# A change to a kernel

A Trainium2 kernel in Tile for eight cores. Each change is traced through the code before it is run; then its result is given, and at the end why.

## The inputs

From the reference program:

~~~python
D_MODEL = 1024
BATCH = 1
SEQ = 1024
DEPTH = 1
N_META = 16
CHUNK = 64
PAD_FRONT = CHUNK - N_META
N_BRANCH = 3
BRANCH_WIDTH = D_MODEL
NORM_EPS = 1e-6
DT_MIN = 0.001
DT_MAX = 0.1
SSD_HEAD_DIM = 64
SSD_HEADS = BRANCH_WIDTH // SSD_HEAD_DIM
SSD_WIDTH = SSD_HEADS * SSD_HEAD_DIM
SSD_GROUPS = 2
SSD_STATE = 128
SSD_CONV = 4
SSD_XBC = SSD_WIDTH + 2 * SSD_GROUPS * SSD_STATE
SC_WIDTH = BRANCH_WIDTH
SC_CONV = 3
DN_HEAD_DIM = 128
DN_HEADS = BRANCH_WIDTH // DN_HEAD_DIM
DN_WIDTH = DN_HEADS * DN_HEAD_DIM
DN_CONV = 4
IN_SIZES = (
    SSD_WIDTH,
    SSD_XBC,
    SSD_HEADS,
    SC_WIDTH,
    SC_WIDTH,
    SC_WIDTH,
    SC_WIDTH,
    3 * DN_WIDTH,
    DN_WIDTH,
    DN_HEADS,
    DN_HEADS,
    N_BRANCH * D_MODEL,
)
IN_WIDTH = sum(IN_SIZES)
kernel_name = "hybrid_ssd_shortconv_gdn_block"
_first_inputs = setup_float32
_narrow_inputs = setup_float32
~~~

The reference program's inputs, by name, type and shape, before any split over the cores:

~~~text
x: bfloat16 [1, 1024, 1024]
meta_tokens: bfloat16 [16, 1024]
norm_pre: bfloat16 [1, 1024]
norm_post: bfloat16 [1, 1024]
w_in: bfloat16 [1, 1024, 13856]
ssd_conv_w: bfloat16 [1, 4, 1536]
ssd_conv_b: bfloat16 [1, 1536]
ssd_dt_bias: bfloat16 [1, 16]
ssd_a_log: bfloat16 [1, 16]
ssd_d: bfloat16 [1, 16]
ssd_norm: bfloat16 [1, 1024]
sc_conv_w: bfloat16 [1, 3, 1024]
dn_conv_w: bfloat16 [1, 4, 3072]
dn_dt_bias: bfloat16 [1, 8]
dn_a_log: bfloat16 [1, 8]
dn_norm: bfloat16 [1, 128]
w_branch: bfloat16 [1, 3, 1024, 1024]
w_out: bfloat16 [1, 1024, 1024]
~~~

## The kernel

This version passes the check below. Parts that the changes do not touch are left out, as marked.

~~~python
import ml_dtypes
import numpy as np
from concourse import bass, mybir
F32 = mybir.dt.float32
BF = mybir.dt.bfloat16
ACT = mybir.ActivationFunctionType
OP = mybir.AluOpType
GROUPS = [list(range(8))]
C = 104
NC_ = 5
PT = C * NC_
OWN = PT // 8
HB = 4 * OWN
D = 1024
EPS = 1e-6
NCH = 2 * NC_
LEVELS = [1, 2, 4, 8, 16, 32, 64]
OFF = dict(z=0, x=1024, B=2048, C=2304, dt=2560, scb=2576, scc=3600, sch=4624, scg=5648,
           q=6672, k=7696, v=8720, dnz=9744, b=10768, a=10776, gate=10784)
def input_shard_spec():
    return {}
def _consts():
# ... lines 23 to 25 left out
    lev = []
# ... lines 27 to 29 left out
    lev = np.stack(lev, axis=1).astype(np.float32)
# ... lines 31 to 36 left out
def kernel(tc, ins, outs):
# ... lines 38 to 48 left out
    pid = nc.sync.partition_id()
# ... lines 50 to 53 left out
    with tc.sbuf_pool(name="big", bufs=1) as big, tc.sbuf_pool(name="cst", bufs=1) as cst, \
            tc.sbuf_pool(name="wk", bufs=2) as wk, \
            tc.psum_pool(name="psA", bufs=2) as psA, tc.psum_pool(name="psG", bufs=4) as psG:
        def ctile(shape, dt, name):
            return cst.tile(shape, dt, name=name)
        def pg(shape, dt=F32):
            return psG.tile(shape, dt, name="g", tag="g")
        XG, WB0, WB1, WB2, WO, SM = 16384, 33024, 49408, 65792, 82176, 98560
        def btile(shape, dt, name, off):
            return big.tile(shape, dt, name=name, offset=off)
# ... lines 64 to 68 left out
        ident = ctile([128, 128], BF, "ident")
# ... lines 70 to 83 left out
        slots.update({nm: 2048 * i for i, nm in enumerate(("scc", "sch", "scb", "scg", "g0", "g1", "g2"))})
        def load_w(nm, col, after=None):
            wt[nm] = btile([128, 8, 128], BF, f"w_{nm}", slots[nm])
            if after is not None:
                nc.vector.tensor_copy(wt[nm][:, 0, 0:1], after)
            nc.sync.dma_start(out=wt[nm][:], in_=w_in[0, :, bass.ds(col, 128)].rearrange("(k p) c -> p k c", p=128))
        for nm in ("k", "q"):
# ... lines 91 to 94 left out
        nrow = 0
        for nm, src, col in (("k", "dn_conv_w", pid * 128 + 1024), ("q", "dn_conv_w", pid * 128),
                             ("v", "dn_conv_w", pid * 128 + 2048), ("x", "ssd_conv_w", pid * 128),
                             ("B", "ssd_conv_w", grp * 128 + 1024), ("C", "ssd_conv_w", grp * 128 + 1280),
                             ("s", "sc_conv_w", pid * 128)):
            kk = 3 if nm == "s" else 4
            row[nm] = [nrow, kk]
            nc.sync.dma_start(out=cwr[nrow:nrow + kk, :], in_=ins[src][0, :, bass.ds(col, 128)])
            nrow += kk
            if nm in ("x", "B", "C"):
                nc.sync.dma_start(out=cwr[nrow:nrow + 1, :], in_=ins["ssd_conv_b"][0:1, bass.ds(col, 128)])
                nrow += 1
                row[nm][1] += 1
        onesb = ctile([128, 128], BF, "onesb")
        nc.vector.memset(onesb[:], 1.0)
        onesf = ctile([C, 128], F32, "onesf")
        nc.vector.memset(onesf[:], 1.0)
        ones = ctile([128, HB], BF, "ones")
        nc.vector.memset(ones[:], 1.0)
        mhalf = ctile([128, 2, OWN], F32, "mhalf")
        nc.gpsimd.memset(mhalf[:], -0.5)
        R96 = ctile([96, C], BF, "R96")
        nc.gpsimd.memset(R96[:], 0.0)
        nc.gpsimd.tensor_scalar(mt[:], mt[:], flag[:, 0:1], 1.0, OP.mult, OP.mult)
        nc.vector.tensor_scalar(xa[:], xa[:], flag[:, 1:2], None, OP.mult)
        nc.vector.tensor_tensor(xo[0][0:16, :], mt[:], xa[:], OP.add)
        xg = [btile([128, 8, 8, OWN], BF, f"xg{p}", XG + 8320 * p) for p in range(2)]
        xs = [ctile([128, 8, OWN], BF, f"xs{p}") for p in range(2)]
        with tc.collective(replica_groups=GROUPS, shared_outs=[xg[0][:], xg[1][:]], sems=2) as cc:
            for p in range(2):
                xn = btile([OWN, D], BF, f"xn{p}", WO + 4096 + 2048 * p)
                ss = wk.tile([OWN, 1], F32, name="ssx", tag="ssx")
                nc.scalar.activation(xn[:], xo[p][:], ACT.Square, accum_out=ss[:])
                nc.vector.tensor_scalar(ss[:], ss[:], 1.0 / D, EPS, OP.mult, OP.add)
                rs = wk.tile([OWN, 1], F32, name="rsx", tag="rsx")
                nc.gpsimd.tensor_tensor(rs[:], ss[:], mhalf[0:OWN, 0, 0:1], OP.pow)
                nc.vector.tensor_scalar(xn[:], xo[p][:], rs[:], None, OP.mult)
                pt = pg([128, 8, OWN + 1], BF)
                for k in range(8):
                    nc.tensor.transpose(pt[:, k, 0:OWN], xn[:, 128 * k:128 * k + 128], ident[0:OWN, 0:OWN])
                nc.vector.tensor_tensor(xs[p][:], pt[:, :, 0:OWN],
                                        gpre[:].unsqueeze(2).to_broadcast([128, 8, OWN]), OP.mult)
                cc.remote_dma_broadcast_einops(xg[p][:].rearrange("p r k t -> p r (k t)"),
                                               xs[p][:].rearrange("p k t -> p (k t)"),
                                               remote_sem=cc.sems[p], repeat="R p c -> S p R c")
                cc.wait_inc(cc.sems[p], 16, acquire=[xg[p][:]])
        pw = psA.tile([128, 512], F32, name="pa", tag="pa")
        for i in range(16):
            nc.tensor.matmul(pw[:], lhsT=onesb[:], rhs=xs[0][:].rearrange("p k t -> p (k t)")[:, 0:512],
                             start=True, stop=True)
        load_w("v", pid * 128 + OFF["v"], xs[1][:, 0, 0:1])
        wsm = ctile([128, 8, 128], BF, "wsm")
        nc.gpsimd.memset(wsm[:], 0.0)
        for c0, col, n in ((0, pid * 2 + OFF["dt"], 2), (2, pid + OFF["a"], 1), (3, pid + OFF["b"], 1)):
            nc.sync.dma_start(out=wsm[:, :, c0:c0 + n],
                              in_=w_in[0, :, bass.ds(col, n)].rearrange("(k p) c -> p k c", p=128))
        identf = ctile([128, 128], F32, "identf")
        m2 = ctile([C, 2, C], BF, "m2")
        lev = ctile([C, len(LEVELS), C], BF, "lev")
        sel = ctile([96, 30], BF, "sel")
        tri = ctile([C, C], F32, "tri")
        load_w("x", pid * 128 + OFF["x"])
        bias3 = ctile([128, 3], BF, "bias3")
        alog3 = ctile([128, 3], BF, "alog3")
        for t, sname, dname in ((bias3, "ssd_dt_bias", "dn_dt_bias"), (alog3, "ssd_a_log", "dn_a_log")):
            nc.sync.dma_start(out=t[:, 0:2], in_=ins[sname][0:1, bass.ds(pid * 2, 2)].to_broadcast([128, 2]))
            nc.sync.dma_start(out=t[:, 2:3], in_=ins[dname][0:1, bass.ds(pid, 1)].to_broadcast([128, 1]))
        nc.sync.dma_start(out=identf[:], in_=t_identf[:, :])
        nc.sync.dma_start(out=tri[:], in_=t_tri[:, :])
# ... lines 164 to 176 left out
        for nm in ("dnz", "z"):
            load_w(nm, pid * 128 + OFF[nm])
        npost = ctile([128, D], BF, "npost")
        nc.sync.dma_start(out=npost[:], in_=ins["norm_post"][0:1, :].to_broadcast([128, D]))
        nc.gpsimd.tensor_scalar(npost[:], npost[:], 0.5, 1.0, OP.mult, OP.mult)
        wb = [None] * 3
        def load_big(nm, src, off):
            t = btile([128, 8, D], BF, nm, off)
            for hf in range(4):
                nc.sync.dma_start(out=t[:, 2 * hf:2 * hf + 2, :],
                                  in_=src[256 * hf:256 * hf + 256, :].rearrange("(k p) c -> p k c", p=128))
            return t
        def load_wb(n, off):
            wb[n] = load_big(f"wb{n}", ins["w_branch"][0, n], off)
        load_wb(1, WB1)
        load_wb(0, WB0)
        load_wb(2, WB2)
        wo = load_big("wo", ins["w_out"][0], WO)
        pcw = pg([128, 32], BF)
        nc.tensor.transpose(pcw[:], cwr[:], ident[0:32, 0:32])
        cwf = ctile([128, 32], F32, "cwf")
        nc.vector.tensor_scalar(cwf[:], pcw[:], 0.5, None, OP.mult)
        dg = {}
        for nm, (r0, kk) in row.items():
            t = ctile([128, kk, 128], BF, f"dg_{nm}")
            for k in range(kk):
                nc.vector.tensor_scalar(t[:, k, :], ident[:], cwf[:, r0 + k:r0 + k + 1], None, OP.mult)
            dg[nm] = t
        def pa():
            return psA.tile([128, HB], F32, name="pa", tag="pa")
        def proj(nm, p):
            ps = [pa(), pa()]
            w = wsm if nm == "sm" else wt[nm]
            for k in range(8):
                for h in range(2):
                    nc.tensor.matmul(ps[h][:], lhsT=w[:, k, :], rhs=xg[p][:, 4 * h:4 * h + 4, k, :],
                                     start=k == 0, stop=k == 7)
            return ps
        hist = {}
        halo = {}
        def newhist(nm):
            hl = 2 if nm == "s" else 3
            t = wk.tile([128, 3 + HB], BF, name="hist", tag="hist", bufs=6)
            if nm not in halo:
                halo[nm] = ctile([128, 3], BF, f"halo_{nm}")
                nc.vector.memset(halo[nm][:], 0.0)
            nc.gpsimd.tensor_copy(t[:, 0:hl], halo[nm][:, 0:hl])
            hist[nm] = t
            return t[:, hl:hl + HB]
        def sethalo(nm):
            hl = 2 if nm == "s" else 3
            nc.gpsimd.tensor_copy(halo[nm][:, 0:hl], hist[nm][:, HB:HB + hl])
        kq = ctile([128, 2, 2 * PT], BF, "kq")
        post = {"k": kq[:, 0, :], "q": kq[:, 1, :]}
        for nm in ("v", "x", "B", "C"):
            post[nm] = ctile([128, 2 * PT], BF, f"p_{nm}")[:]
        def conv(nm, hs):
            hl = 2 if nm == "s" else 3
            ps = [pa(), pa()]
            kk = row[nm][1]
            for k in range(kk):
                for h in range(2):
                    nc.tensor.matmul(ps[h][:], lhsT=dg[nm][:, k, :], rhs=hs[h][:, k:k + HB] if k <= hl else ones[:],
                                     start=k == 0, stop=k == kk - 1)
            return ps
        def silu(o, ps, scale):
            th = wk.tile([128, HB], BF, name="th", tag="th", bufs=3)
            nc.scalar.activation(th[:], ps[:], ACT.Tanh, scale=scale)
            nc.vector.scalar_tensor_tensor(o, th[:], 1.0, ps[:], OP.add, OP.mult)
        def convproj(nm, p):
            ps = proj(nm, p)
            hs = []
            for h in range(2):
                nc.scalar.activation(newhist(nm), ps[h][:], ACT.Copy)
                sethalo(nm)
                hs.append(hist[nm])
            def second():
                pc = conv(nm, hs)
                for h in range(2):
                    t0 = p * PT + h * HB
                    silu(post[nm][:, t0:t0 + HB], pc[h], 1.0)
            return second
        zz = {}
        def zproj(nm, p):
            ps = proj(nm, p)
            zz[nm] = wk.tile([128, PT], BF, name=f"zz_{nm}", tag=f"zz_{nm}", bufs=1)
            for h in range(2):
                silu(zz[nm][:, h * HB:h * HB + HB], ps[h], 0.5)
        yb = {nm: [ctile([128, PT], BF, f"y_{nm}{p}") for p in range(2)] for nm in ("ssd", "dn")}
        gs = [None, None]
        def newgs(p):
            gs[p] = wk.tile([128, 8, 4, OWN], BF, name="gs", tag="gs", bufs=1)
        def gates(n, p):
            ps = proj(f"g{n}", p)
            for h in range(2):
                nc.scalar.activation(gs[p][:, 4 * h:4 * h + 4, n, :], ps[h][:].rearrange("p (r t) -> p r t", t=OWN),
                                     ACT.Tanh, scale=0.5)
        def scproj(p):
            csb, bsb, hs = [], [], []
            def scc():
                ps = proj("scc", p)
                for h in range(2):
                    t = wk.tile([128, HB], BF, name="csb", tag="csb")
                    nc.scalar.activation(t[:], ps[h][:], ACT.Copy)
                    csb.append(t)
            def sch():
                ps = proj("sch", p)
                for h in range(2):
                    nc.vector.tensor_tensor(newhist("s"), ps[h][:], csb[h][:], OP.mult)
                    sethalo("s")
                    hs.append(hist["s"])
            def scb():
                ps = proj("scb", p)
                for h in range(2):
                    t = wk.tile([128, HB], BF, name="bsb", tag="bsb")
                    nc.scalar.activation(t[:], ps[h][:], ACT.Copy)
                    bsb.append(t)
            def scs():
                pc = conv("s", hs)
                for h in range(2):
                    nc.vector.tensor_tensor(csb[h][:], pc[h][:], bsb[h][:], OP.mult)
            def scg():
                ps = proj("scg", p)
                for h in range(2):
                    silu(bsb[h][:], ps[h], 0.5)
                    nc.gpsimd.tensor_tensor(gs[p][:, 4 * h:4 * h + 4, 3, :],
                                            csb[h][:].rearrange("p (r t) -> p r t", t=OWN),
                                            bsb[h][:].rearrange("p (r t) -> p r t", t=OWN), OP.mult)
            return [scc, sch, scb, scs, scg]
        rkk = [ctile([C, NC_, 2], F32, f"rkk{p}") for p in range(2)]
        nrm = [ctile([C, NC_, 2], F32, f"nrm{p}") for p in range(2)]
        s2 = [ctile([C, NC_, 2], F32, f"s2{p}") for p in range(2)]
        br = [ctile([C, NC_], F32, f"br{p}") for p in range(2)]
        br2 = [ctile([C, NC_], F32, f"br2{p}") for p in range(2)]
        ek = [ctile([C, NC_], F32, f"ek{p}") for p in range(2)]
        ec = [ctile([C, NC_], F32, f"ec{p}") for p in range(2)]
        dt2 = [ctile([C, NC_, 2], F32, f"dt2{p}") for p in range(2)]
        def prep(p):
            tl = slice(p * PT, (p + 1) * PT)
            cs = slice(p * NC_, (p + 1) * NC_)
            sq = btile([128, 2, PT], BF, f"sq{p}", SM + 4160)
            nc.gpsimd.tensor_tensor(sq[:], kq[:, :, tl], kq[:, :, tl], OP.mult)
            ps = pg([C, NC_, 2])
            for c in range(NC_):
                t0 = c * C
                for i in range(2):
                    nc.tensor.matmul(ps[:, c, i:i + 1], lhsT=sq[:, i, t0:t0 + C], rhs=onesb[:, 0:1],
                                     start=True, stop=True, skip_group_check=True)
            nc.vector.tensor_scalar(s2[p][:], ps[:], EPS, None, OP.add)
            s2f = s2[p][:].rearrange("p c i -> p (c i)")
            nc.gpsimd.tensor_tensor(rkk[p][:].rearrange("p c i -> p (c i)"), s2f, mhalf[0:C, 0, 0:10], OP.pow)
            nc.vector.tensor_tensor(nrm[p][:], s2[p][:], rkk[p][:], OP.mult)
            rk = rkk[p][:, :, 0]
            nc.gpsimd.tensor_tensor(br[p][:], beta[:, cs], rk, OP.mult)
            nc.gpsimd.tensor_tensor(br2[p][:], br[p][:], rk, OP.mult)
            nc.gpsimd.tensor_tensor(ek[p][:], erem[:, cs, 2], rk, OP.mult)
            nc.vector.tensor_scalar(ec[p][:], s2[p][:, :, 1], 128.0 * EPS, None, OP.mult)
            nc.gpsimd.tensor_copy(dt2[p][:], sp[:, cs, 0:2])
        S = {}
        st = {}
        def chunk_prep(p, c):
            g = p * NC_ + c
            t0 = g * C
            tl = slice(t0, t0 + C)
            d = st[g] = {}
            pt = pg([C, 4, 128], BF)
            for i, nm in enumerate(("k", "v", "x", "B")):
                nc.tensor.transpose(pt[:, i, :], post[nm][:, tl], ident[:])
            R2 = wk.tile([C, 256], BF, name="R2", tag="R2", bufs=5)
            kd = wk.tile([C, 128], BF, name="kd", tag="kd", bufs=5)
            xc = wk.tile([C, 2, 64], BF, name="xc", tag="xc", bufs=5)
            xd = wk.tile([C, 2, 64], BF, name="xd", tag="xd", bufs=5)
            bt = wk.tile([C, 128], BF, name="bt", tag="bt", bufs=5)
            nc.vector.tensor_scalar(R2[:, 0:128], pt[:, 1, :], nrm[p][:, c, 0:1], None, OP.mult)
            nc.scalar.activation(R2[:, 128:256], pt[:, 0, :], ACT.Copy, scale=necg[:, g:g + 1])
            nc.scalar.activation(kd[:], pt[:, 0, :], ACT.Copy, scale=ek[p][:, c:c + 1])
            nc.vector.tensor_tensor(xc[:], pt[:, 2, :].rearrange("p (h e) -> p h e", h=2),
                                    dt2[p][:, c, :].unsqueeze(2).to_broadcast([C, 2, 64]), OP.mult)
            nc.scalar.activation(bt[:], pt[:, 3, :], ACT.Copy)
            nc.gpsimd.tensor_tensor(xd[:], xc[:], erem[:, g, 0:2].unsqueeze(2).to_broadcast([C, 2, 64]), OP.mult)
            pb = pg([128, 3, C])
            for i in range(3):
                nc.tensor.matmul(pb[:, i, :], lhsT=sel[:, 3 * g + i:3 * g + i + 1].to_broadcast([96, 128]), rhs=R96[:], start=i == 0, stop=False,
                                 skip_group_check=True)
            ea = wk.tile([128, 3, C], BF, name="ea", tag="ea", bufs=2)
            nc.scalar.activation(ea[:], pb[:], ACT.Exp)
            nc.tensor.matmul(pb[0:C], lhsT=ident[0:C, 0:C], rhs=m2[:, 1, :].unsqueeze(1).to_broadcast([C, 3, C]),
                             start=False, stop=True, skip_group_check=True)
            dec = wk.tile([C, 3, C], BF, name="dec", tag="dec", bufs=2)
            for i in range(3):
                nc.scalar.activation(dec[:, i, :], pb[0:C, i, :], ACT.Exp, bias=ncum[:, g, i:i + 1])
            qe = wk.tile([128, C], BF, name="qe", tag="qe", bufs=5)
            nc.gpsimd.tensor_tensor(qe[:], post["q"][:, tl], ea[:, 2, :], OP.mult)
            ce = wk.tile([128, 2, C], BF, name="ce", tag="ce", bufs=5)
            nc.gpsimd.tensor_tensor(ce[:], post["C"][:, tl].unsqueeze(1).to_broadcast([128, 2, C]), ea[:, 0:2, :], OP.mult)
            dm = wk.tile([C, C], BF, name="dm", tag="dm", bufs=2)
            nc.gpsimd.tensor_tensor(dm[:], dec[:, 2, :], m2[:, 0, :], OP.mult)
            pk = pg([C, 3, C])
            nc.tensor.matmul(pk[:, 0:2, :], lhsT=post["k"][:, tl], rhs=kq[:, :, tl], start=True, stop=True)
            nc.tensor.matmul(pk[:, 2, :], lhsT=post["B"][:, tl], rhs=post["C"][:, tl], start=True, stop=True)
            LT = wk.tile([C, C], BF, name="LT", tag="LT", bufs=5)
            QK = wk.tile([C, C], BF, name="QK", tag="QK", bufs=5)
            nc.vector.scalar_tensor_tensor(LT[:], pk[:, 0, :], br2[p][:, c:c + 1], dm[:], OP.mult, OP.mult)
            nc.vector.scalar_tensor_tensor(QK[:], pk[:, 1, :], rkk[p][:, c, 0:1], dec[:, 2, :], OP.mult, OP.mult)
            ml = wk.tile([C, 2, C], BF, name="ml", tag="ml", bufs=5)
            nc.vector.tensor_tensor(ml[:], dec[:, 0:2, :], pk[:, 2, :].unsqueeze(1).to_broadcast([C, 2, C]), OP.mult)
            d.update(R2=R2, kd=kd, xc=xc, xd=xd, bt=bt, qe=qe, ce=ce, LT=LT, QK=QK, ml=ml)
        def inverse(gs):
            n = len(gs)
            X = XT = None
            for i, b in enumerate(LEVELS):
                lastl = i == len(LEVELS) - 1
                pT = pg([C, n, C])
                for j, g in enumerate(gs):
                    nc.tensor.matmul(pT[:, j, :], lhsT=st[g]["LT"][:], rhs=ident[0:C, 0:C] if X is None else X[:, j, :],
                                     start=j == 0, stop=False, skip_group_check=True)
                    nc.tensor.matmul(pT[:, j, :], lhsT=ident[0:C, 0:C], rhs=ident[0:C, 0:C],
                                     start=False, stop=True, skip_group_check=True)
                T = wk.tile([C, n, C], BF, name="T", tag="T", bufs=3)
                nc.vector.tensor_tensor(T[:], pT[:], lev[:, i, :].unsqueeze(1).to_broadcast([C, n, C]), OP.mult)
                pXT = pg([C, n, C])
                for j, g in enumerate(gs):
                    nc.tensor.matmul(pXT[:, j, :], lhsT=T[:, j, :], rhs=ident[0:C, 0:C] if X is None else XT[:, j, :],
                                     start=True, stop=True, skip_group_check=True)
                if X is None:
                    Xn = T
                elif not lastl:
                    pX = pg([C, n, C])
                    for j, g in enumerate(gs):
                        nc.tensor.matmul(pX[:, j, :], lhsT=XT[:, j, :], rhs=T[:, j, :],
                                         start=True, stop=True, skip_group_check=True)
                    Xn = wk.tile([C, n, C], BF, name="X", tag="X", bufs=3)
                    nc.vector.tensor_copy(Xn[:], pX[:])
                XTn = wk.tile([C, n, C], BF, name="XT", tag="XT", bufs=4)
                nc.scalar.activation(XTn[:], pXT[:], ACT.Copy)
                X, XT = Xn, XTn
            for j, g in enumerate(gs):
                st[g]["XT"] = XT[:, j, :]
        def chunk_gdn(p, c):
            g = p * NC_ + c
            t0 = g * C
            d = st[g]
            pu = pg([C, 256])
            nc.tensor.matmul(pu[:], lhsT=d["XT"], rhs=d["R2"][:], start=True, stop=True)
            uw = wk.tile([C, 256], BF, name="uw", tag="uw", bufs=4)
            nc.vector.tensor_scalar(uw[:], pu[:], br[p][:, c:c + 1], None, OP.mult)
            pgp = pg([128, 256])
            nc.tensor.matmul(pgp[:, 0:128], lhsT=uw[:, 128:256], rhs=d["kd"][:], start=True, stop=True)
            nc.tensor.matmul(pgp[:, 128:128 + C], lhsT=uw[:, 128:256], rhs=d["QK"][:], start=True, stop=True)
            GT = wk.tile([128, 128], BF, name="GT", tag="GT", bufs=4)
            nc.scalar.activation(GT[:], pgp[:, 0:128], ACT.Copy)
            PTt = wk.tile([128, C], BF, name="PTt", tag="PTt", bufs=4)
            nc.vector.tensor_tensor(PTt[:], pgp[:, 128:128 + C], d["qe"][:], OP.add)
            first = "b" not in S
            ps = pg([128, 128])
            nc.tensor.matmul(ps[:], lhsT=d["kd"][:], rhs=uw[:, 0:128], start=True, stop=first)
            Sb_old = S.get("b")
            if not first:
                nc.tensor.matmul(ps[:], lhsT=GT[:], rhs=Sb_old[:], start=False, stop=True)
            Sb = wk.tile([128, 128], BF, name="Sb", tag="Sb", bufs=3)
            Sf = wk.tile([128, 128], F32, name="Sf", tag="Sf", bufs=3)
            if first:
                nc.vector.tensor_copy(Sb[:], ps[:])
                nc.vector.tensor_copy(Sf[:], ps[:])
            else:
                nc.vector.scalar_tensor_tensor(Sb[:], S["f"][:], etot[:, g, 2:3], ps[:], OP.mult, OP.add)
                nc.vector.scalar_tensor_tensor(Sf[:], S["f"][:], etot[:, g, 2:3], ps[:], OP.mult, OP.add)
            S["b"], S["f"] = Sb, Sf
            po = pg([C, 128])
            nc.tensor.matmul(po[:], lhsT=d["QK"][:], rhs=uw[:, 0:128], start=True, stop=first)
            if not first:
                nc.tensor.matmul(po[:], lhsT=PTt[:], rhs=Sb_old[:], start=False, stop=True)
            junk = wk.tile([C, 128], BF, name="junko", tag="junko")
            ss = wk.tile([C, 1], F32, name="sso", tag="sso", bufs=4)
            nc.scalar.activation(junk[:], po[:], ACT.Square, accum_out=ss[:])
            nc.gpsimd.tensor_scalar(ss[:], ss[:], 1.0 / 128, ec[p][:, c:c + 1], OP.mult, OP.add)
            f = wk.tile([C, 1], F32, name="fo", tag="fo", bufs=4)
            nc.gpsimd.tensor_tensor(f[:], ss[:], mhalf[0:C, 0, 0:1], OP.pow)
            on = wk.tile([C, 128], BF, name="on", tag="on")
            nc.vector.tensor_scalar(on[:], po[:], f[:], None, OP.mult)
            pt = pg([128, C], BF)
            nc.tensor.transpose(pt[:], on[:], ident[0:C, 0:C])
            nc.vector.scalar_tensor_tensor(yb["dn"][p][:, c * C:c * C + C], pt[:], dnh[:], zz["dnz"][:, c * C:c * C + C],
                                           OP.mult, OP.mult)
        def chunk_ssd(p, c):
            g = p * NC_ + c
            t0 = g * C
            d = st[g]
            py = pg([128, C])
            first = "hb" not in S
            for h in range(2):
                hs = slice(64 * h, 64 * h + 64)
                nc.tensor.matmul(py[hs, :], lhsT=d["xc"][:, h, :], rhs=d["ml"][:, h, :], start=True, stop=first,
                                 skip_group_check=True)
                if not first:
                    nc.tensor.matmul(py[hs, :], lhsT=S["hb"][:, hs], rhs=d["ce"][:, h, :], start=False, stop=True,
                                     skip_group_check=True)
            if g < NCH - 1:
                ps = pg([128, 128])
                nc.tensor.matmul(ps[:], lhsT=d["bt"][:], rhs=d["xd"][:].rearrange("p h e -> p (h e)"),
                                 start=True, stop=True)
                hf = wk.tile([128, 128], F32, name="hf", tag="hf", bufs=3)
                hb = wk.tile([128, 128], BF, name="hb", tag="hb", bufs=3)
                if first:
                    nc.vector.tensor_copy(hf[:], ps[:])
                else:
                    for h in range(2):
                        hs = slice(64 * h, 64 * h + 64)
                        nc.vector.scalar_tensor_tensor(hf[:, hs], S["hf"][:, hs], etot[:, g, h:h + 1], ps[:, hs],
                                                       OP.mult, OP.add)
                nc.gpsimd.tensor_copy(hb[:], hf[:])
                S["hb"], S["hf"] = hb, hf
            yv = wk.tile([128, C], BF, name="yv", tag="yv")
            nc.vector.scalar_tensor_tensor(yv[:], post["x"][:, t0:t0 + C], dvf[:], py[:], OP.mult, OP.add)
            nc.vector.tensor_tensor(yb["ssd"][p][:, c * C:c * C + C], yv[:], zz["z"][:, c * C:c * C + C], OP.mult)
        dnh = ctile([128, 1], F32, "dnh")
        nc.gpsimd.tensor_scalar(dnh[:], dnw[:], 0.5, 1.0, OP.mult, OP.mult)
# ... lines 494 to 497 left out
        def a2a(nm, p):
            src = gs[p][:].rearrange("p s n t -> p (s n t)") if nm == "gs" else yb[nm][p][:]
            n = 4 if nm == "gs" else 1
            o = wk.tile([128, 8, n * OWN], BF, name=f"r_{nm}", tag=f"r_{nm}", bufs=2 if nm == "gs" else 1)
            with tc.collective(replica_groups=GROUPS, shared_outs=[o[:]], sems=1) as cc:
                inc = cc.remote_dma_broadcast_einops(o[:], src, remote_sem=cc.sems[0],
                                                     rearrange="R p (S t) -> S p R t")
                cc.wait_inc(cc.sems[0], inc, acquire=[o[:]])
            return o[:].rearrange("p r (n t) -> p r n t", n=n)
        def ssd_norm(r4):
            r = r4[:, :, 0, :]
            q = wk.tile([128, 8, OWN], BF, name="sqs", tag="sqs", bufs=1)
            nc.gpsimd.tensor_tensor(q[:], r, r, OP.mult)
            ps = pg([OWN, 2])
            for j in range(8):
                nc.tensor.matmul(ps[:, j // 4:j // 4 + 1], lhsT=q[:, j, :], rhs=onesb[:, 0:1],
                                 start=j == 0, stop=j % 4 == 3, skip_group_check=True)
            v = wk.tile([OWN, 2], F32, name="rsv", tag="rsv", bufs=1)
            nc.vector.tensor_scalar(v[:], ps[:], 1.0 / 2048, EPS, OP.mult, OP.add)
            rs = wk.tile([OWN, 2], F32, name="rss", tag="rss", bufs=1)
            nc.gpsimd.tensor_tensor(rs[:], v[:], mhalf[0:OWN, 0, 0:2], OP.pow)
            rd = wk.tile([OWN, 2, OWN], F32, name="rd", tag="rd", bufs=1)
            for gI in range(2):
                nc.vector.tensor_scalar(rd[:, gI, :], identf[0:OWN, 0:OWN], rs[:, gI:gI + 1], None, OP.mult)
            pr = pg([128, 2, OWN])
            nc.tensor.matmul(pr[:], lhsT=onesf[0:OWN, :], rhs=rd[:], start=True, stop=True)
            o = wk.tile([128, 8, OWN], BF, name="yns", tag="yns", bufs=1)
            for j in range(8):
                nc.vector.scalar_tensor_tensor(o[:, j, :], r[:, j, :], snh[:, j:j + 1], pr[:, j // 4, :],
                                               OP.mult, OP.mult)
            return o[:]
        def branch(n, p, y, gr, acc):
            if n == 2:
                o = btile([128, 8, OWN], BF, f"mg{p}", SM + 6208)
            else:
                o = acc if acc is not None else btile([128, 8, OWN], F32, f"acc{p}", SM + 4096)
            for mh in range(2):
                ps = pg([128, 4, OWN])
                for m in range(4):
                    mm = 4 * mh + m
                    for r in range(8):
                        nc.tensor.matmul(ps[:, m, :], lhsT=wb[n][:, r, mm * 128:mm * 128 + 128], rhs=y[:, r, :],
                                         start=m == 0 and r == 0, stop=r == 7, skip_group_check=True)
                ms = slice(4 * mh, 4 * mh + 4)
                if acc is None:
                    nc.vector.scalar_tensor_tensor(o[:, ms, :], gr[:, ms, n, :], 1.0, ps[:], OP.add, OP.mult)
                else:
                    tmp = wk.tile([128, 4, OWN], F32, name="btmp", tag="btmp", bufs=1)
                    nc.vector.scalar_tensor_tensor(tmp[:], gr[:, ms, n, :], 1.0, ps[:], OP.add, OP.mult)
                    nc.vector.tensor_tensor(o[:, ms, :], tmp[:], acc[:, ms, :], OP.add)
            return o
        og = [None, None]
        def final(p, merged):
            res = btile([OWN, D], BF, f"res{p}", SM)
            ssf = wk.tile([OWN, 2], F32, name="ssf", tag="ssf")
            pos = []
            for hf in range(2):
                po = psG.tile([OWN, 512], F32, name="g", tag="g")
                for m in range(8):
                    nc.tensor.matmul(po[:], lhsT=merged[:, m, :], rhs=wo[:, m, 512 * hf:512 * hf + 512],
                                     start=m == 0, stop=m == 7)
                junk = btile([OWN, 512], BF, f"junk{p}{hf}", SM + 2048 + 1024 * hf)
                nc.scalar.activation(junk[:], po[:], ACT.Square, accum_out=ssf[:, hf:hf + 1])
                pos.append(po)
            s1 = wk.tile([OWN, 1], F32, name="s1", tag="s1")
            nc.vector.tensor_tensor(s1[:], ssf[:, 0:1], ssf[:, 1:2], OP.add)
            nc.vector.tensor_scalar(s1[:], s1[:], 0.25 / D, EPS, OP.mult, OP.add)
            rs = wk.tile([OWN, 1], F32, name="rsf", tag="rsf")
            nc.gpsimd.tensor_tensor(rs[:], s1[:], mhalf[0:OWN, 0, 0:1], OP.pow)
            for hf in range(2):
                cs = slice(512 * hf, 512 * hf + 512)
                tmp = btile([OWN, 512], F32, f"rtmp{p}{hf}", SM + 2048)
                nc.vector.scalar_tensor_tensor(tmp[:], pos[hf][:], rs[:], npost[0:OWN, cs], OP.mult, OP.mult)
                nc.vector.tensor_tensor(res[:, cs], tmp[:], xo[p][:, cs], OP.add)
            o = btile([OWN, 8, D], BF, f"og{p}", 0)
            with tc.collective(replica_groups=GROUPS, shared_outs=[o[:]], sems=1) as cc:
                inc = cc.remote_dma_broadcast_einops(o[:], res[:], remote_sem=cc.sems[0], repeat="R p c -> S p R c")
                cc.wait_inc(cc.sems[0], inc, acquire=[o[:]])
            if p == 0:
                nc.sync.dma_start(out=out_d[0:OWN - 16, :], in_=o[16:OWN, 0, :])
                nc.sync.dma_start(out=out_d[OWN - 16:PT - 16, :].rearrange("(r t) d -> t r d", t=OWN), in_=o[:, 1:8, :])
            else:
                nc.sync.dma_start(out=out_d[PT - 16:2 * PT - 16, :].rearrange("(r t) d -> t r d", t=OWN), in_=o[:])
        def pipeline(items):
            pending = None
            for it in items:
                nxt = it()
                if pending is not None:
                    pending()
                pending = nxt
            if pending is not None:
                pending()
        def cp(nm, p):
            return lambda: convproj(nm, p)
        def zp(nm, p):
            return lambda: zproj(nm, p)
        raw = ctile([C, NCH, 4], F32, "raw")
        pst = pg([C, NCH, 4])
        def smallproj(p):
            smr = btile([4, PT], F32, f"smr{p}", SM + 2080 * p)
            ps = proj("sm", p)
            for h in range(2):
                nc.vector.tensor_copy(smr[:, h * HB:h * HB + HB], ps[h][0:4, :])
            def second():
                for c in range(NC_):
                    nc.tensor.transpose(pst[:, p * NC_ + c, :], smr[:, c * C:c * C + C], identf[0:4, 0:4])
            return second
        pipeline([cp("k", 0), cp("q", 0), lambda: smallproj(0), lambda: smallproj(1),
                  cp("v", 0), cp("x", 0), cp("B", 0), cp("C", 0), zp("dnz", 0), zp("z", 0)])
        nc.vector.tensor_copy(raw[:], pst[:])
        t1 = ctile([C, NCH, 3], F32, "t1")
        nc.vector.tensor_tensor(t1[:], raw[:, :, 0:3], bias3[0:C, :].unsqueeze(1).to_broadcast([C, NCH, 3]), OP.add)
        ab = ctile([C, NCH, 3], F32, "ab")
        nc.vector.scalar_tensor_tensor(ab[:], t1[:], -1.0, t1[:], OP.mult, OP.max)
# ... lines 612 to 617 left out
        da = ctile([C, NCH, 3], F32, "da")
        nc.vector.scalar_tensor_tensor(da[:], sp[:], -1.0, nea[0:C, :].unsqueeze(1).to_broadcast([C, NCH, 3]),
                                       OP.mult, OP.mult)
        daf = da[:].rearrange("p c i -> p (c i)")
        psc = pg([128, 2, 32])
        nc.tensor.matmul(psc[0:C, 0, 0:30], lhsT=tri[:], rhs=daf, start=True, stop=True)
        nc.tensor.matmul(psc[:, 1, 0:30], lhsT=onesf[:], rhs=daf, start=True, stop=True)
# ... lines 625 to 638 left out
        nc.scalar.activation(necg[:], cum[:, :, 2], ACT.Exp)
        nc.vector.tensor_scalar(necg[:], necg[:], -1.0, None, OP.mult)
        beta = ctile([C, NCH], F32, "beta")
        nc.scalar.activation(beta[:], raw[:, :, 3], ACT.Tanh, scale=0.5)
        nc.vector.tensor_scalar(beta[:], beta[:], 0.5, 0.5, OP.mult, OP.add)
        psr = pg([32, C])
        nc.tensor.transpose(psr[0:30, :], cumf, identf[0:C, 0:C])
        r1 = ctile([30, C], F32, "r1")
# ... lines 647 to 651 left out
        nc.vector.tensor_copy(lo[:], r1[:])
        nc.vector.tensor_tensor(r2[:], r1[:], lo[:], OP.subtract)
        nc.vector.tensor_copy(R96[64:94, :], r2[:])
        def recurrences(p, cs):
            for c in cs:
                chunk_prep(p, c)
            inverse([p * NC_ + c for c in cs])
            for c in cs:
                chunk_gdn(p, c)
                chunk_ssd(p, c)
        rec = {}
        prep(0)
        recurrences(0, (0, 1, 2))
        recurrences(0, (3, 4))
        rec["ssd", 0] = a2a("ssd", 0)
        rec["dn", 0] = a2a("dn", 0)
        pipeline([cp(nm, 1) for nm in ("k", "q", "v", "x", "B", "C")] + [zp("dnz", 1), zp("z", 1)])
        for nm in ("scc", "sch", "scb", "scg"):
            load_w(nm, pid * 128 + OFF[nm])
        for n in range(3):
            load_w(f"g{n}", pid * 128 + OFF["gate"] + n * D)
        prep(1)
        recurrences(1, (0, 1, 2))
        recurrences(1, (3, 4))
        for p in range(2):
            newgs(p)
            pipeline(scproj(p) + [lambda n=n: gates(n, p) for n in range(3)])
            rec["gs", p] = a2a("gs", p)
        for p in range(2):
            if p == 1:
                rec["ssd", 1] = a2a("ssd", 1)
                rec["dn", 1] = a2a("dn", 1)
            gr = rec["gs", p]
            acc = branch(1, p, gr[:, :, 3, :], gr, None)
            acc = branch(0, p, ssd_norm(rec["ssd", p]), gr, acc)
            final(p, branch(2, p, rec["dn", p][:, :, 0, :], gr, acc))
~~~

## The check

Each version is built for the chip and then run in the instruction-level simulator with its race detector on. The run must end, and the outputs must be finite and agree with the reference within bounds. A version can fail by a data race, a semaphore race, a deadlock, NaN or inf, wrong values, a read of memory that it has not written, or a refusal by the build. The simulator fills memory that was never written with NaN and refuses most reads of bytes that still belong to an earlier tile. Tile gives a tile its slot at its first write; tiles of one tag take their slots in the order in which the code first writes them, while other ready work may be reordered; a deadlock over slots is found when the kernel is built.

## Change 1, to the kernel above

~~~diff
--- before.py
+++ after.py
@@ -105,13 +105,12 @@
                 nc.sync.dma_start(out=cwr[nrow:nrow + 1, :], in_=ins["ssd_conv_b"][0:1, bass.ds(col, 128)])
                 nrow += 1
                 row[nm][1] += 1
-        onesb = ctile([128, 128], BF, "onesb")
-        nc.vector.memset(onesb[:], 1.0)
         onesf = ctile([C, 128], F32, "onesf")
         nc.vector.memset(onesf[:], 1.0)
         ones = ctile([128, HB], BF, "ones")
         nc.vector.memset(ones[:], 1.0)
-        mhalf = ctile([128, 2, OWN], F32, "mhalf")
+        onesb = ones[:, 0:128]
+        mhalf = ctile([128, 1, 16], F32, "mhalf")
         nc.gpsimd.memset(mhalf[:], -0.5)
         R96 = ctile([96, C], BF, "R96")
         nc.gpsimd.memset(R96[:], 0.0)
@@ -120,7 +119,13 @@
         nc.vector.tensor_tensor(xo[0][0:16, :], mt[:], xa[:], OP.add)
         xg = [btile([128, 8, 8, OWN], BF, f"xg{p}", XG + 8320 * p) for p in range(2)]
         xs = [ctile([128, 8, OWN], BF, f"xs{p}") for p in range(2)]
-        with tc.collective(replica_groups=GROUPS, shared_outs=[xg[0][:], xg[1][:]], sems=2) as cc:
+        r_in = {(nm, p): ctile([128, 8, n * OWN], BF, f"r_{nm}{p}")
+                for nm, n in (("gs", 4), ("ssd", 1), ("dn", 1)) for p in range(2)}
+        lanes = list(r_in)
+        blk = tc.collective(replica_groups=GROUPS,
+                            shared_outs=[xg[0][:], xg[1][:]] + [t[:] for t in r_in.values()], sems=8)
+        cc = blk.__enter__()
+        if True:
             for p in range(2):
                 xn = btile([OWN, D], BF, f"xn{p}", WO + 4096 + 2048 * p)
                 ss = wk.tile([OWN, 1], F32, name="ssx", tag="ssx")
@@ -140,10 +145,10 @@
                 cc.wait_inc(cc.sems[p], 16, acquire=[xg[p][:]])
         pw = psA.tile([128, 512], F32, name="pa", tag="pa")
         for i in range(16):
-            nc.tensor.matmul(pw[:], lhsT=onesb[:], rhs=xs[0][:].rearrange("p k t -> p (k t)")[:, 0:512],
+            nc.tensor.matmul(pw[:], lhsT=onesb, rhs=xs[0][:].rearrange("p k t -> p (k t)")[:, 0:512],
                              start=True, stop=True)
         load_w("v", pid * 128 + OFF["v"], xs[1][:, 0, 0:1])
-        wsm = ctile([128, 8, 128], BF, "wsm")
+        wsm = btile([128, 8, 128], BF, "wsm", WO + 8192)
         nc.gpsimd.memset(wsm[:], 0.0)
         for c0, col, n in ((0, pid * 2 + OFF["dt"], 2), (2, pid + OFF["a"], 1), (3, pid + OFF["b"], 1)):
             nc.sync.dma_start(out=wsm[:, :, c0:c0 + n],
@@ -191,7 +196,6 @@
         load_wb(1, WB1)
         load_wb(0, WB0)
         load_wb(2, WB2)
-        wo = load_big("wo", ins["w_out"][0], WO)
         pcw = pg([128, 32], BF)
         nc.tensor.transpose(pcw[:], cwr[:], ident[0:32, 0:32])
         cwf = ctile([128, 32], F32, "cwf")
@@ -313,7 +317,6 @@
         dt2 = [ctile([C, NC_, 2], F32, f"dt2{p}") for p in range(2)]
         def prep(p):
             tl = slice(p * PT, (p + 1) * PT)
-            cs = slice(p * NC_, (p + 1) * NC_)
             sq = btile([128, 2, PT], BF, f"sq{p}", SM + 4160)
             nc.gpsimd.tensor_tensor(sq[:], kq[:, :, tl], kq[:, :, tl], OP.mult)
             ps = pg([C, NC_, 2])
@@ -326,6 +329,8 @@
             s2f = s2[p][:].rearrange("p c i -> p (c i)")
             nc.gpsimd.tensor_tensor(rkk[p][:].rearrange("p c i -> p (c i)"), s2f, mhalf[0:C, 0, 0:10], OP.pow)
             nc.vector.tensor_tensor(nrm[p][:], s2[p][:], rkk[p][:], OP.mult)
+        def prep_b(p):
+            cs = slice(p * NC_, (p + 1) * NC_)
             rk = rkk[p][:, :, 0]
             nc.gpsimd.tensor_tensor(br[p][:], beta[:, cs], rk, OP.mult)
             nc.gpsimd.tensor_tensor(br2[p][:], br[p][:], rk, OP.mult)
@@ -381,37 +386,45 @@
             ml = wk.tile([C, 2, C], BF, name="ml", tag="ml", bufs=5)
             nc.vector.tensor_tensor(ml[:], dec[:, 0:2, :], pk[:, 2, :].unsqueeze(1).to_broadcast([C, 2, C]), OP.mult)
             d.update(R2=R2, kd=kd, xc=xc, xd=xd, bt=bt, qe=qe, ce=ce, LT=LT, QK=QK, ml=ml)
-        def inverse(gs):
-            n = len(gs)
-            X = XT = None
+        def inverse(batches):
+            X = [None] * len(batches)
+            XT = [None] * len(batches)
+            idc = ident[0:C, 0:C]
             for i, b in enumerate(LEVELS):
                 lastl = i == len(LEVELS) - 1
-                pT = pg([C, n, C])
-                for j, g in enumerate(gs):
-                    nc.tensor.matmul(pT[:, j, :], lhsT=st[g]["LT"][:], rhs=ident[0:C, 0:C] if X is None else X[:, j, :],
-                                     start=j == 0, stop=False, skip_group_check=True)
-                    nc.tensor.matmul(pT[:, j, :], lhsT=ident[0:C, 0:C], rhs=ident[0:C, 0:C],
-                                     start=False, stop=True, skip_group_check=True)
-                T = wk.tile([C, n, C], BF, name="T", tag="T", bufs=3)
-                nc.vector.tensor_tensor(T[:], pT[:], lev[:, i, :].unsqueeze(1).to_broadcast([C, n, C]), OP.mult)
-                pXT = pg([C, n, C])
-                for j, g in enumerate(gs):
-                    nc.tensor.matmul(pXT[:, j, :], lhsT=T[:, j, :], rhs=ident[0:C, 0:C] if X is None else XT[:, j, :],
-                                     start=True, stop=True, skip_group_check=True)
-                if X is None:
-                    Xn = T
-                elif not lastl:
-                    pX = pg([C, n, C])
-                    for j, g in enumerate(gs):
-                        nc.tensor.matmul(pX[:, j, :], lhsT=XT[:, j, :], rhs=T[:, j, :],
+                T = []
+                for q, gs_ in enumerate(batches):
+                    n = len(gs_)
+                    pT = pg([C, n, C])
+                    nc.tensor.matmul(pT[:], lhsT=idc, rhs=idc.unsqueeze(1).to_broadcast([C, n, C]), start=True,
+                                     stop=False, skip_group_check=True)
+                    for j, g in enumerate(gs_):
+                        nc.tensor.matmul(pT[:, j, :], lhsT=st[g]["LT"][:], rhs=idc if X[q] is None else X[q][:, j, :],
+                                         start=False, stop=True, skip_group_check=True)
+                    t = wk.tile([C, n, C], BF, name="T", tag="T", bufs=3)
+                    nc.vector.tensor_tensor(t[:], pT[:], lev[:, i, :].unsqueeze(1).to_broadcast([C, n, C]), OP.mult)
+                    T.append(t)
+                for q, gs_ in enumerate(batches):
+                    n = len(gs_)
+                    pXT = pg([C, n, C])
+                    for j, g in enumerate(gs_):
+                        nc.tensor.matmul(pXT[:, j, :], lhsT=T[q][:, j, :], rhs=idc if X[q] is None else XT[q][:, j, :],
                                          start=True, stop=True, skip_group_check=True)
-                    Xn = wk.tile([C, n, C], BF, name="X", tag="X", bufs=3)
-                    nc.vector.tensor_copy(Xn[:], pX[:])
-                XTn = wk.tile([C, n, C], BF, name="XT", tag="XT", bufs=4)
-                nc.scalar.activation(XTn[:], pXT[:], ACT.Copy)
-                X, XT = Xn, XTn
-            for j, g in enumerate(gs):
-                st[g]["XT"] = XT[:, j, :]
+                    Xn = T[q]
+                    if X[q] is not None and not lastl:
+                        pX = pg([C, n, C])
+                        for j, g in enumerate(gs_):
+                            nc.tensor.matmul(pX[:, j, :], lhsT=XT[q][:, j, :], rhs=T[q][:, j, :],
+                                             start=True, stop=True, skip_group_check=True)
+                        Xn = wk.tile([C, n, C], BF, name="X", tag="X", bufs=4)
+                        nc.vector.tensor_copy(Xn[:], pX[:])
+                    XTn = wk.tile([C, n, C], BF, name="XT", tag="XT", bufs=4)
+                    nc.scalar.activation(XTn[:], pXT[:], ACT.Copy)
+                    X[q], XT[q] = Xn, XTn
+                yield
+            for q, gs_ in enumerate(batches):
+                for j, g in enumerate(gs_):
+                    st[g]["XT"] = XT[q][:, j, :]
         def chunk_gdn(p, c):
             g = p * NC_ + c
             t0 = g * C
@@ -498,11 +511,9 @@
         def a2a(nm, p):
             src = gs[p][:].rearrange("p s n t -> p (s n t)") if nm == "gs" else yb[nm][p][:]
             n = 4 if nm == "gs" else 1
-            o = wk.tile([128, 8, n * OWN], BF, name=f"r_{nm}", tag=f"r_{nm}", bufs=2 if nm == "gs" else 1)
-            with tc.collective(replica_groups=GROUPS, shared_outs=[o[:]], sems=1) as cc:
-                inc = cc.remote_dma_broadcast_einops(o[:], src, remote_sem=cc.sems[0],
-                                                     rearrange="R p (S t) -> S p R t")
-                cc.wait_inc(cc.sems[0], inc, acquire=[o[:]])
+            o, sem = r_in[nm, p], cc.sems[2 + lanes.index((nm, p))]
+            inc = cc.remote_dma_broadcast_einops(o[:], src, remote_sem=sem, rearrange="R p (S t) -> S p R t")
+            cc.wait_inc(sem, inc, acquire=[o[:]])
             return o[:].rearrange("p r (n t) -> p r n t", n=n)
         def ssd_norm(r4):
             r = r4[:, :, 0, :]
@@ -546,7 +557,6 @@
                     nc.vector.scalar_tensor_tensor(tmp[:], gr[:, ms, n, :], 1.0, ps[:], OP.add, OP.mult)
                     nc.vector.tensor_tensor(o[:, ms, :], tmp[:], acc[:, ms, :], OP.add)
             return o
-        og = [None, None]
         def final(p, merged):
             res = btile([OWN, D], BF, f"res{p}", SM)
             ssf = wk.tile([OWN, 2], F32, name="ssf", tag="ssf")
@@ -569,24 +579,28 @@
                 tmp = btile([OWN, 512], F32, f"rtmp{p}{hf}", SM + 2048)
                 nc.vector.scalar_tensor_tensor(tmp[:], pos[hf][:], rs[:], npost[0:OWN, cs], OP.mult, OP.mult)
                 nc.vector.tensor_tensor(res[:, cs], tmp[:], xo[p][:, cs], OP.add)
-            o = btile([OWN, 8, D], BF, f"og{p}", 0)
-            with tc.collective(replica_groups=GROUPS, shared_outs=[o[:]], sems=1) as cc:
-                inc = cc.remote_dma_broadcast_einops(o[:], res[:], remote_sem=cc.sems[0], repeat="R p c -> S p R c")
-                cc.wait_inc(cc.sems[0], inc, acquire=[o[:]])
+            return res
+        def send_out(co, p, res, o):
+            inc = co.remote_dma_broadcast_einops(o[:], res[:], remote_sem=co.sems[p], repeat="R p c -> S p R c")
+            co.wait_inc(co.sems[p], inc, acquire=[o[:]])
             if p == 0:
                 nc.sync.dma_start(out=out_d[0:OWN - 16, :], in_=o[16:OWN, 0, :])
                 nc.sync.dma_start(out=out_d[OWN - 16:PT - 16, :].rearrange("(r t) d -> t r d", t=OWN), in_=o[:, 1:8, :])
             else:
                 nc.sync.dma_start(out=out_d[PT - 16:2 * PT - 16, :].rearrange("(r t) d -> t r d", t=OWN), in_=o[:])
-        def pipeline(items):
-            pending = None
-            for it in items:
-                nxt = it()
-                if pending is not None:
-                    pending()
-                pending = nxt
-            if pending is not None:
-                pending()
+        class Filler:
+            def __init__(self):
+                self.items, self.pending = [], None
+            def step(self, n=1):
+                for _ in range(n):
+                    nxt = self.items.pop(0)() if self.items else None
+                    if self.pending is not None:
+                        self.pending()
+                    self.pending = nxt
+            def flush(self):
+                while self.items or self.pending is not None:
+                    self.step()
+        fill = Filler()
         def cp(nm, p):
             return lambda: convproj(nm, p)
         def zp(nm, p):
@@ -602,8 +616,9 @@
                 for c in range(NC_):
                     nc.tensor.transpose(pst[:, p * NC_ + c, :], smr[:, c * C:c * C + C], identf[0:4, 0:4])
             return second
-        pipeline([cp("k", 0), cp("q", 0), lambda: smallproj(0), lambda: smallproj(1),
-                  cp("v", 0), cp("x", 0), cp("B", 0), cp("C", 0), zp("dnz", 0), zp("z", 0)])
+        fill.items += [cp("k", 0), cp("q", 0), lambda: smallproj(0), lambda: prep(0), lambda: smallproj(1),
+                       cp("v", 0), cp("x", 0), cp("B", 0), cp("C", 0), zp("dnz", 0), zp("z", 0)]
+        fill.step(6)
         nc.vector.tensor_copy(raw[:], pst[:])
         t1 = ctile([C, NCH, 3], F32, "t1")
         nc.vector.tensor_tensor(t1[:], raw[:, :, 0:3], bias3[0:C, :].unsqueeze(1).to_broadcast([C, NCH, 3]), OP.add)
@@ -652,36 +667,63 @@
         nc.vector.tensor_copy(lo[:], r1[:])
         nc.vector.tensor_tensor(r2[:], r1[:], lo[:], OP.subtract)
         nc.vector.tensor_copy(R96[64:94, :], r2[:])
-        def recurrences(p, cs):
-            for c in cs:
+        def recurrence(p):
+            for c in range(NC_):
                 chunk_prep(p, c)
-            inverse([p * NC_ + c for c in cs])
-            for c in cs:
+                yield
+            yield from inverse([[p * NC_ + c for c in (0, 1, 2)], [p * NC_ + c for c in (3, 4)]])
+            for c in range(NC_):
                 chunk_gdn(p, c)
                 chunk_ssd(p, c)
+                yield
+        def reload():
+            for nm in ("scc", "sch", "scb", "scg"):
+                load_w(nm, pid * 128 + OFF[nm])
+            for n in range(3):
+                load_w(f"g{n}", pid * 128 + OFF["gate"] + n * D)
+        def run(gen, rate):
+            due = 0.0
+            for _ in gen:
+                due += rate
+                while due >= 1.0:
+                    fill.step()
+                    due -= 1.0
         rec = {}
-        prep(0)
-        recurrences(0, (0, 1, 2))
-        recurrences(0, (3, 4))
+        fill.step(3)
+        prep_b(0)
+        fill.items += [cp("k", 1), cp("q", 1), cp("v", 1), lambda: prep(1), cp("x", 1), cp("B", 1), cp("C", 1),
+                       lambda: prep_b(1), zp("dnz", 1), zp("z", 1), reload]
+        wo = load_big("wo", ins["w_out"][0], WO)
+        run(recurrence(0), 0.7)
+        fill.flush()
         rec["ssd", 0] = a2a("ssd", 0)
         rec["dn", 0] = a2a("dn", 0)
-        pipeline([cp(nm, 1) for nm in ("k", "q", "v", "x", "B", "C")] + [zp("dnz", 1), zp("z", 1)])
-        for nm in ("scc", "sch", "scb", "scg"):
-            load_w(nm, pid * 128 + OFF[nm])
-        for n in range(3):
-            load_w(f"g{n}", pid * 128 + OFF["gate"] + n * D)
-        prep(1)
-        recurrences(1, (0, 1, 2))
-        recurrences(1, (3, 4))
+        def send_gs(p):
+            rec["gs", p] = a2a("gs", p)
+        mg = [None, None]
+        ysn = [None, None]
+        def norm_ssd(p):
+            ysn[p] = ssd_norm(rec["ssd", p])
+        def mix(n, p):
+            gr = rec["gs", p]
+            y = ysn[p] if n == 0 else gr[:, :, 3, :] if n == 1 else rec["dn", p][:, :, 0, :]
+            mg[p] = branch(n, p, y, gr, mg[p])
         for p in range(2):
-            newgs(p)
-            pipeline(scproj(p) + [lambda n=n: gates(n, p) for n in range(3)])
-            rec["gs", p] = a2a("gs", p)
-        for p in range(2):
-            if p == 1:
-                rec["ssd", 1] = a2a("ssd", 1)
-                rec["dn", 1] = a2a("dn", 1)
-            gr = rec["gs", p]
-            acc = branch(1, p, gr[:, :, 3, :], gr, None)
-            acc = branch(0, p, ssd_norm(rec["ssd", p]), gr, acc)
-            final(p, branch(2, p, rec["dn", p][:, :, 0, :], gr, acc))
+            fill.items += [lambda p=p: newgs(p)] + scproj(p) + [lambda n=n, p=p: gates(n, p) for n in range(3)]
+            fill.items += [lambda p=p: send_gs(p)]
+        fill.items += [lambda: norm_ssd(0), lambda: mix(1, 0), lambda: mix(0, 0), lambda: mix(2, 0)]
+        run(recurrence(1), 1.2)
+        fill.flush()
+        rec["ssd", 1] = a2a("ssd", 1)
+        rec["dn", 1] = a2a("dn", 1)
+        blk.__exit__(None, None, None)
+        og = [btile([OWN, 8, D], BF, f"og{p}", 16384 * p) for p in range(2)]
+        with tc.collective(replica_groups=GROUPS, shared_outs=[og[0][:], og[1][:]], sems=2) as co:
+            res0 = final(0, mg[0])
+            send_out(co, 0, res0, og[0])
+            mix(1, 1)
+            norm_ssd(1)
+            mix(0, 1)
+            mix(2, 1)
+            res1 = final(1, mg[1])
+            send_out(co, 1, res1, og[1])
~~~

### Trace

1. The hunks, in order.
   - `onesb` becomes the view `ones[:, 0:128]`; `mhalf` shrinks to [128, 1, 16].
   - Six `r_in` tiles go into `cst`. One collective block with 8 semaphores stays open until `blk.__exit__`.
   - `wsm` moves to `WO + 8192`, and the `wo` load moves later.
   - `prep` is split into `prep` and `prep_b`.
   - `inverse` becomes a generator over two batches (tags T, X, XT; X gets 4 slots).
   - `a2a` uses `r_in` and `cc.sems[2..7]`. `final` is split, and `og` takes offsets 0 and 16384.
   - `pipeline` becomes `Filler`, and `recurrence` is driven by `run(gen, rate)`.
   - The mixing of branches becomes fill items.

2. `onesb` and `mhalf`. The memset of `ones` covers 128 partitions and `HB` = 260 columns, so columns 0:128 are written before the view is read. Visible `mhalf` reads reach at most `0:10` of 16 columns, on at most 104 partitions. Both stay in bounds.

3. Space in `cst` and `wk`, in bytes per partition. `r_in` takes 2·4160 + 4·1040 = 12480; the old `r_` tags took 2·4160 + 2·1040 = 10400, so the growth is 2080. The fourth X slot adds 3·104·2 = 624. Savings are 2048 (`wsm`), 256 (`onesb`) and 520 − 64 = 456 (`mhalf`). The net is −56 before padding, so there is no visible growth.

4. Does `wsm` collide in `big`? It takes WO+8192 to WO+10240. The `xn` tiles take WO+4096 to WO+8192, so they are disjoint. `wo` is written after `smallproj(1)`, the last reader of `wsm`, in code order. The first slot offsets and the tiles of lines 64 to 83 are left out, so nothing more is claimed there.

5. Semaphores. `lanes` holds gs0, gs1, ssd0, ssd1, dn0, dn1, giving indices 2 to 7. Each is incremented by one exchange and waited for once with its own `inc`; 0 and 1 serve `xg`. Within this block no semaphore serves two exchanges. `co` asks for two semaphores, one per `p`.

6. `inverse` slots. Level 0 writes T into slots 0 and 1; level 1 writes slots 2 and 0. Slot 0 held batch 0's level-0 T, also its X, last read by level 1's `pT` of batch 0, issued before batch 1's T. Level 2 takes 1 and 2, whose readers precede. X has two live per level in 4 slots. XT has 14 writes; the last two occupy slots 0 and 1 until `chunk_gdn`, and the next recurrence starts at 2 and 3. No cycle appears.

7. `pT` accumulation. The first matmul with `start=True` covers all n·104 columns (1248 bytes for n = 3, within one bank). Per-chunk matmuls then add with `start=False`. By the Trainium skill's PSUM page, the start clears the bank's written bits and its own write sets those of these columns, so later matmuls add. The sum I + LT·X is kept.

8. `Filler`, first trips. `step` runs the next item, then the previous item's pending half, then stores the new half. For `fill.step(6)`:
   - Step 1: k projection, pending k2.
   - Step 2: q projection, k2 runs, pending q2.
   - Step 3: `smallproj(0)`, q2 runs.
   - Step 4: `prep(0)`, then the first transposes to `pst`. Both halves of `kq` needed by `prep(0)` are written by now.
   - Step 5: `smallproj(1)`, nothing pending.
   - Step 6: v projection, then the second transposes to `pst`; pending v2.

   `raw` copies `pst` after both sets of transposes, so that read is sound.

9. `fill.step(3)` next: x projection with v2; B projection with x2; C projection with B2. Pending is now C2, the half that runs `silu(post[nm][:, t0:t0 + HB], pc[h], 1.0)` for C. Items left are dnz0 and z0. The next lines, `prep_b(0)`, the append to `fill.items` and the `wo` load, do not call `step`.

10. Question: is C2 emitted before `chunk_prep(0, 0)`? `run(recurrence(0), 0.7)` enters the generator first. `chunk_prep(0, 0)` is emitted, then `due` = 0.7 and no step is taken. `chunk_prep(0, 1)` is emitted, `due` = 1.4, and only now `fill.step()` runs dnz0 and then C2. Both chunks read `post["C"][:, tl]`, columns 0:104 and 104:208, in `nc.gpsimd.tensor_tensor(ce[:], post["C"]...)` and as `rhs` of the matmul into `pk[:, 2, :]`.

    The `p_C` tile is made by `ctile` with no memset. `silu` under `conv` is its only printed writer, and C2 is its first call. The old code flushed all of `pipeline` before `recurrences`. Dependencies follow the code's order, so reordering cannot supply a producer emitted after the reader. The read finds bytes never written. It does not depend on timing.

11. The other post tiles in `chunk_prep(0, 0)`: k and q from step 3 or earlier, v2, x2 and B2 from step 9. All are written. `dt2`, `br2` and `ek` come from `prep_b(0)`, after `beta` and `rkk`; `erem` is written in the left-out lines. Only C is late.

12. Does the fill overtake the reads of `zz`? The recurrence has 5 + 7 + 5 = 17 yields. At rate 0.7 the steps are dnz0, z0, k1, q1, v1, `prep(1)`, x1, B1, C1, `prep_b(1)`, dnz1. The eleventh falls at yield 16 (0.7·16 = 11.2), after chunk 3 of the output loop. `zproj` rebinds `zz[nm]` to a fresh tile. `chunk_gdn(0, 4)` then reads `zz["dnz"]` of part 1 where part 0 is needed. That is a second fault: finite but wrong gates for columns 416:520. `zz["z"]` is replaced only in the flush, so `chunk_ssd(0, 4)` keeps part 0.

13. `prep(1)` at step 6 follows q2, which ran with v1 at step 5; that order is sound. The `post` columns of part 1 are separate from part 0's.

14. `og1` at 16384 to 32768 covers `xg`, whose projections are all emitted by the second `fill.flush()`. `og0` at 0 follows every projection weight use likewise. `acc` at SM+4096 to 6176 and `mg` at SM+6208 do not overlap.

15. Weighing. The read of `p_C` by chunks 0 and 1 is certain on every schedule and comes early, before the misbound `dnz` gate of chunk 4 can be seen as wrong values. NaN could be the visible form were the read let through, but its cause is a read of unwritten memory. The forecast is a refused read of memory never written.

Verdict before the run: it reads memory that it has not written, or goes out of bounds (chance of passing: 3 in 100).

### Result

The version read memory that it had not written, or went out of bounds.

~~~text
concourse.bass_interp.WorkerFailure: Worker process crashed during simulation: 1 (exit code 1), 2 (exit code 1), 3 (exit code 1), 4 (exit code 1), 5 (exit code 1), 6 (exit code 1), 7 (exit code 1), 8 (exit code 1)
Worker 1 raised RuntimeError: Attempt to read data for sbuf tensor p_C_330 (id: 70) accessed memory that's uninitialized
(The other workers' errors are in this exception's `raised`, and on stderr.)
~~~

## Trying a fix

Steps 9 and 10 found it: the uninitialized `p_C_330` is `post["C"]`, unwritten because `fill.step(3)` leaves C2 pending; workers 1 to 8 crash alike. A fourth step emits C2. The misbinding of step 12 is mended by queueing part 1's gate projections after `run(recurrence(0), 0.7)`.

~~~diff
--- before.py
+++ after.py
@@ -690,10 +690,11 @@
                     due -= 1.0
         rec = {}
-        fill.step(3)
+        fill.step(4)
         prep_b(0)
         fill.items += [cp("k", 1), cp("q", 1), cp("v", 1), lambda: prep(1), cp("x", 1), cp("B", 1), cp("C", 1),
-                       lambda: prep_b(1), zp("dnz", 1), zp("z", 1), reload]
+                       lambda: prep_b(1)]
         wo = load_big("wo", ins["w_out"][0], WO)
         run(recurrence(0), 0.7)
+        fill.items += [zp("dnz", 1), zp("z", 1), reload]
         fill.flush()
         rec["ssd", 0] = a2a("ssd", 0)
~~~

The fourth step runs dnz0 and then C2, so both halves of part 0's columns of `p_C` are written before chunk 0. Nine items then remain for eleven steps of the recurrence, and z0 comes after the second yield, before any output chunk. Part 1's `zz` tiles follow the last reader of part 0's. No tile grows. The remaining risk is a later fault hidden by the early crash, such as one in the long collective block or the shared offsets. Chance of passing: 84 in 100.

The patched version passed the check.

The pass confirms that the fourth step closes the read. The `zz` hunk was not tested alone, so step 12's fault stays unproven by a run. "workers 1 to 8 crash alike" goes too far: all eight exit with code 1, but only worker 1's error is shown. The patch cures the fault and gives up emitting part 1's dnz projection inside `recurrence(0)`; keying `zz` by part would be another place. The patched version was not run on a chip.

## Why change 1 failed

The rule comes from the message, for reads like these: a read of bytes that nothing has written is refused. Before the change, the first `pipeline` call ran every item and its deferred half before any recurrence, which protected these reads. A chip would be harmed too (not run): by the code, no earlier writer exists for these reads to wait on, so leftover bytes enter `ce` and `ml`, and through them the output.

The trace in hindsight. The forecast was right. Step 10 decided it, and its `due` values 0.7 and 1.4 recount correctly.

Step 14 is false in "covers `xg`": `og1` spans 16384 to 32768, while the second `xg` runs from 24704 to 33024, so its last 256 bytes lie outside.

Step 12's second fault recounts: 17 yields, eleventh step at yield 16, chunk 4 at columns 416:520. No run showed it, because the read stopped the version first. The patched version lacks it by its code: `zp("dnz", 1)` is queued after `run(recurrence(0), 0.7)`, so `zz["dnz"]` is not rebound during `recurrence(0)`.

Step 1 overstates its last hunk: only part 0's mixing becomes fill items, while part 1's `mix` calls are written directly in the `co` block. Step 7 writes LT·X, but `lhsT=` makes the transpose of `LT` the factor; that the sum is kept stands.

Step 4 set the left-out slot offsets aside. The first result settles only the C read; the pass shows that nothing else in the patched version fails the check.

To carry over. When a flushing pipeline becomes a stepped one whose items return a deferred half, count which half is still pending at the first consumer's emission: the last item stepped has emitted its projection but not its result.
